# A change to a kernel

A Trainium2 kernel in raw Bass. Each change is traced through the code before it is run; then its result is given, and at the end why.

## The inputs

From the reference program:

~~~python
D_MODEL = 1024
BATCH = 1
SEQ = 1024
DEPTH = 2
CHUNK = 64
N_MIXERS = 2
EPS = 1e-6
RET_HEADS = 4
RET_QK_DIM = D_MODEL // RET_HEADS
RET_V_DIM = 2 * D_MODEL // RET_HEADS
RET_QK_WIDTH = RET_HEADS * RET_QK_DIM
RET_WIDTH = RET_HEADS * RET_V_DIM
ROPE_BASE = 10000.0
ATT_HEADS = 16
ATT_HEAD_DIM = 2 * D_MODEL // ATT_HEADS
ATT_WIDTH = ATT_HEADS * ATT_HEAD_DIM
LEFT_CHUNKS = 8
BAND = (LEFT_CHUNKS + 1) * CHUNK
MAX_REL = 2 * CHUNK
N_RET_LAYERS = (DEPTH + 1) // 2
N_ATT_LAYERS = DEPTH // 2
DEPTH_2 = 1
POOL_WINDOWS = (2, 4, 8, 16)
POOL_WIDTH = D_MODEL // 2
POOL_GROUP = POOL_WIDTH // len(POOL_WINDOWS)
N_HEADS = 8
QK_NOPE = 64
QK_ROPE = 32
QK_HEAD = QK_NOPE + QK_ROPE
V_HEAD = 64
ATTN_WIDTH = N_HEADS * V_HEAD
Q_LORA = D_MODEL // 4
KV_LORA = D_MODEL // 8
MIX_WIDTH = POOL_WIDTH + ATTN_WIDTH
IN_SPLITS = (POOL_WIDTH, POOL_WIDTH, Q_LORA, KV_LORA, QK_ROPE, ATTN_WIDTH)
IN_WIDTH = sum(IN_SPLITS)
ROPE_THETA = 10000.0
Q_BLOCK = 128
def setup_inputs(seed=0):
    out = dict(first_inputs(seed))
    for name, value in second_inputs(seed + 1).items():
        if name != "x":
            out[name + "_2"] = value
    return out
def setup_inputs(seed=0):
    import zlib
    import numpy as np
    out = dict(_drawn_inputs(seed))
    spreads = {}
    factors = {'att_q_g': 8.0,
     'att_k_g': 8.0,
     'att_rel_bias': 2.772,
     'ada_b_2': 6.256,
     'norm_g_2': 6.959,
     'pool_scale_2': 8.0,
     'g_q_lat_2': 8.0,
     'w_uq_2': 5.587,
     'g_kv_lat_2': 8.0,
     'g_qnorm_2': 8.0,
     'g_knorm_2': 8.0}
    for name, (base, spread) in spreads.items():
        noise = np.random.default_rng([zlib.crc32(name.encode()), seed]).standard_normal(out[name].shape)
        drawn = base * np.exp(spread * noise) if base else spread * noise
        out[name] = __import__('jax').numpy.asarray(drawn.astype(out[name].dtype))
    for name, factor in factors.items():
        out[name] = (out[name] * factor).astype(out[name].dtype)
    return out
~~~

## The kernel

This version passes the check below. Parts that the changes do not touch are left out, as marked.

~~~python
from contextlib import ExitStack
import math
import numpy as np
import concourse.bass as bass
from concourse import mybir
F32 = mybir.dt.float32
F32R = mybir.dt.float32r
I32 = mybir.dt.int32
ALU = mybir.AluOpType
ACT = mybir.ActivationFunctionType
AX = mybir.AxisListType
P = 128
D = 1024
S = 1024
NT = S // P
# ... lines 16 to 30 left out
LH, LQK, LNOPE, LROPE, LV = 8, 96, 64, 32, 64
# ... lines 32 to 61 left out
RING = 4
# ... lines 63 to 82 left out
WSLOTS, PRODUCT, OUT, UP = _ring()
# ... lines 84 to 98 left out
def raw_pair(l, p):
    order = (R11, R12, R22, R21)
    j = order[p % 4]
    if l < 2:
        return j, FIRST_BLOCK[l + 1] + 8 * l + p // 4 + 1
    return j, 48 + (1 if p % 4 < 3 else 0) + p // 4 + 1
def build_program(nc, t):
    with ExitStack() as ctx:
# ... lines 107 to 143 left out
        w_hi = place("w_hi", 128, [P, RING, 512], F32R)
        w_lo = place("w_lo", 136, [P, RING, 512], F32R)
# ... lines 146 to 214 left out
        l_t = [[[place(f"l_t{n}{k}{low}", at + 4 * low, [P, NT, P], F32R) for low in range(2)]
                for k, at in enumerate(row)] for n, row in enumerate(((96, 48), (112, 120)))]
        l_p = [place(f"l_p{n}", at, [P, S]) for n, at in enumerate((56, 108, 104))]
        l_pT = [[[place(f"l_pT{low}{n}{c}", at, [P, 4, 2 * P], F32R) for c, at in enumerate(row)]
                 for n, row in enumerate(rows)] for low, rows in enumerate((((144, 148), (152, 156)), ((160, 60), (196, 200))))]
        raw_mix = [place(f"raw_mix{j}", 4 * j, [P, 1024]) for j in range(4)]
        sb("arena", [P, ARENA * 256])
        ld = [sem(f"raw_in{j}") for j in range(5)]
        second_in = sem("second_in")
        w_rounded, w_split, w_used = sem("w_rounded"), sem("w_split"), sem("w_used")
# ... lines 225 to 274 left out
        def out_end(l, c):
            return OUT[l, c] + PAIRS[l] // 2
# ... lines 277 to 325 left out
        def w_source(n):
            kind = WSLOTS[n]
            if kind[0] == "P":
                _, s, i, j = kind
                nw = BLOCKS[s][3]
                if i == 0 and s - 1 in FIRST_BLOCK[0:3]:
                    return second_quad(s)[:, 2 * j:2 * j + 2]
                return raw_quad(SOURCE[i], s)[:, 2 * j:2 * j + 2]
            if kind[0] == "U":
                j, e = (R11, R12, R22)[kind[1] // 2], kind[1] % 2
            else:
                _, l, c, k = kind
                slot = c * (PAIRS[l] // 2) + k
                j, e = raw_pair(l, slot // 2)[0], slot % 2
                if l == 2:
                    return raw_mix[j][:, 512 * e:512 * e + 512]
            return raw[j][:, 512 * e:512 * e + 512]
        def w_ring(ring, n):
            kind = WSLOTS[n]
            if kind[0] == "U":
                if ring is w_lo:
                    return up_lo[kind[1] // 2][:, kind[1] % 2]
                return (w_hi if kind[1] < 4 else w_lo)[:, n % RING]
            if kind[0] == "P":
                nw = BLOCKS[kind[1]][3]
                return ring[:, n % RING].rearrange("p (k n) -> p k n", k=2)[:, :, 0:nw]
            return ring[:, n % RING]
# ... lines 353 to 365 left out
        def o_pair(tensors, l, a, kp):
            if l == 0:
                return tensors[a][:, kp // 2, 2 * (kp % 2):2 * (kp % 2) + 2]
            return tensors[a][:, 2 * kp:2 * kp + 2, :]
# ... lines 370 to 373 left out
        def o_split_count(l, a, kp):
            return O_SPLITS[l] + a * (PAIRS[l] // 4) + kp + 1
# ... lines 376 to 416 left out
        def l_head_half(h, k, c, low):
            return l_t[h % 2][k][low][0:LQK, 4 * c:4 * c + 4]
# ... lines 419 to 428 left out
        def _(sp):
            def load_raw(j, s):
# ... lines 431 to 433 left out
                sp.dma_start(raw_quad(j, s), t["w"][w0:w0 + 4, :, c0:c0 + nw].rearrange("k p n -> p k n"))\
                    .then_inc(ld[j], 16)
            def load_second(l):
                s = FIRST_BLOCK[l] + 1
                if l:
                    sp.wait_ge(w_used, out_end(l - 1, 3))
                nw, w0 = BLOCKS[s][3], BLOCKS[s][0]
                sp.dma_start(second_quad(s), t["w"][w0:w0 + 4, :, 0:nw].rearrange("k p n -> p k n")).then_inc(second_in, 16)
            def load_pair(l, p):
                j, _ = raw_pair(l, p)
                w0 = out_rows(l, p)
                sp.dma_start((raw_mix if l == 2 else raw)[j][:, :].rearrange("p (k n) -> p k n", k=2),
                             t["w"][w0:w0 + 2].rearrange("k p n -> p k n")).then_inc(ld[j], 16)
            def load_up(p):
                j, w0 = (R11, R12, R22)[p], MIX0 + 32 + (4, 0, 2)[p]
                sp.dma_start(raw[j][:, :].rearrange("p (k n) -> p k n", k=2),
                             t["w"][w0:w0 + 2].rearrange("k p n -> p k n")).then_inc(ld[j], 16)
            def next_pair(l, p):
                sp.wait_ge(w_split, OUT[l, 0] + 2 * (p - 4) + 2)
# ... lines 453 to 547 left out
            def out_loads(l, first_of_next):
# ... lines 549 to 565 left out
                if first_of_next is not None:
                    for j, p in ((R11, 4), (R12, 3), (R22, 2), (R21, 1)):
                        sp.wait_ge(w_split, OUT[l, 0] + 2 * (PAIRS[l] - p) + 2)
# ... lines 569 to 621 left out
            def r_after(i):
                sp.wait_ge(w_used, product_end(11, i))
# ... lines 624 to 655 left out
            if LAST > 0:
# ... lines 657 to 672 left out
                def a_after(i):
                    sp.wait_ge(w_used, product_end(27, i))
# ... lines 675 to 692 left out
                for h in range(1, AH):
                    if h + 1 < AH:
                        sp.wait_ge(a_max, NT * h)
                        a_load_bias(h + 1)
                    sp.wait_ge(a_odone, NT * h)
                    if h + 3 < AH:
                        a_load(h + 3)
                        for a in range(2):
                            a_load_g(h + 3, a)
                sp.wait_ge(a_sdone, NT * (AH - 1))
                gate_load(1)
                sp.wait_ge(a_odone, NT * AH)
                out_loads(1, FIRST_BLOCK[2] if LAST > 1 else None)
            if LAST > 1:
                def l_second():
                    in_memory(LAT)
                    sp.dma_start(l_lat[:, :, :], rows_of(LAT).rearrange("(m p) n -> p m n", p=P)).then_inc(l_latin, 16)
                def l_first():
                    in_memory(LU)
                    sp.wait_ge(n_turned, 48)
                    for n in range(4):
                        sp.dma_start(l_u[:, n, PAD:PAD + S], rows_of(LU)[n * P:(n + 1) * P, :]).then_inc(l_uin[n], 16)
                    sp.dma_start(l_pw[:, :, :], t["pool_w"]).then_inc(l_consts, 16)
                    sp.dma_start(l_edge[:, :, :, :], t["edge"]).then_inc(l_consts, 16)
                    sp.dma_start(st[:, 184:192].bitcast(I32), t["pos2"]).then_inc(l_consts, 16)
                    sp.dma_start(qk_rows[:, 0], t["g_qnorm"][LNOPE:].partition_broadcast(P)).then_inc(l_consts, 16)
                    sp.dma_start(qk_rows[:, 1], t["g_knorm"][LNOPE:].partition_broadcast(P)).then_inc(l_consts, 16)
                def l_after(i):
                    sp.wait_ge(w_used, product_end(31, i))
                    if i == 0:
                        sp.dma_start(cos2[:, :, :], t["inv2"].partition_broadcast(P)).then_inc(l_consts, 16)
                    if i == 5:
                        in_memory(LGP)
                        for a in range(2):
                            sp.dma_start(l_o[a][:, 0:4], rows_of(LGP)[:, 512 * a:512 * a + 512].rearrange(
                                "(g p) n -> p g n", p=P)).then_inc(l_gpin, 16)
                    if i == 6:
                        in_memory(LGA)
                        for a in range(2):
                            sp.dma_start(l_o[a][:, 4:8], rows_of(LGA)[:, 512 * a:512 * a + 512].rearrange(
                                "(g p) n -> p g n", p=P)).then_inc(l_gain, 16)
                projections(2, {29: l_first, 30: l_second}, l_after)
                sp.wait_ge(l_hturned, 4 * LH)
                for n in range(4):
                    load_pair(2, n)
                sp.wait_ge(l_odone, NT * LH // 2)
                gate_load(2)
                out_loads(2, None)
            sp.wait_ge(m_st, 16 * (14 if LAST else 9))
            for b in range(4):
                sp.wait_ge(x_saved[b], 16 * (2 * (LAST + 1) + 1))
# ... lines 744 to 750 stand in the diff
                pool.wait_ge(l_sq, NT + L_ROTATED[g][1])
                if g:
                    pool.wait_ge(l_kchain, 5 + NT - DVE_SCALED)
                x1, x2, ((cos1, sin1), (cos2_, sin2_)) = query_parts(g)
                t1, t2 = (l_scratch4[:, n, 0:L_ROTATED[g][1] - L_ROTATED[g][0]] for n in range(2))
                pool.tensor_tensor(t1, x1, sin1, ALU.mult)
                pool.tensor_tensor(t2, x2, sin2_, ALU.mult)
                pool.tensor_tensor(x1, x1, cos1, ALU.mult)
                pool.tensor_tensor(x2, x2, cos2_, ALU.mult).then_inc(l_kchain, 1)
                pool.wait_ge(l_kchain, 4 + 2 * g + NT - DVE_SCALED)
                pool.tensor_tensor(x1, x1, t2, ALU.subtract)
                pool.tensor_tensor(x2, x2, t1, ALU.add).then_inc(l_kchain, 1)
            def key_rotation():
                def chained(ins, n):
                    ins.then_inc(l_kchain, 1)
                    pool.wait_ge(l_kchain, n)
                pool.wait_ge(rope_tables, 4)
                pool.wait_ge(l_consts, 16 * 6)
                pool.wait_ge(l_latin, 16)
                pool.wait_ge(w_split, product_end(31, 3))
                for n in (1, 0):
                    for e in range(2):
                        row = qk_rows[:, n, e * HR:(e + 1) * HR].unsqueeze(1).to_broadcast([P, NT, HR])
                        for c, table in enumerate((cos2, sin2)):
                            ins = pool.tensor_tensor(l_tables_[:, n, e, c], table[:, :, :], row, ALU.mult)
                chained(ins, 1)
                x1, x2 = l_lat[:, :, QLAT + KVLAT:QLAT + KVLAT + HR], l_lat[:, :, QLAT + KVLAT + HR:]
                y1, y2 = l_kr[:, :, 0:HR], l_kr[:, :, HR:]
                (cos1, sin1), (cos2_, sin2_) = [[l_tables_[:, 1, e, c] for c in range(2)] for e in range(2)]
                pool.tensor_tensor(l_fr[:, 0], x1, sin1, ALU.mult)
                pool.tensor_tensor(l_fr[:, 1], x2, sin2_, ALU.mult)
                pool.tensor_tensor(y1, x1, cos1, ALU.mult)
                chained(pool.tensor_tensor(y2, x2, cos2_, ALU.mult), 2)
                pool.tensor_tensor(y1, y1, l_fr[:, 1], ALU.subtract)
                chained(pool.tensor_tensor(y2, y2, l_fr[:, 0], ALU.add), 3)
                pool.wait_ge(w_used, product_end(31, 4))
                pool.tensor_copy(l_k[:, :, :].rearrange("p m (h n) -> p m h n", h=LH)[:, :, :, LNOPE:],
                                 l_kr[:, :, :].unsqueeze(2).to_broadcast([P, NT, LH, LROPE])).then_inc(l_rcopied, 1)
            def l_gate(h, a, scaled):
                tile = l_o[a][l_rows(h), 4 + h // 2].rearrange("p (m n) -> p m n", m=NT)
                pool.wait_ge(l_gain, 32)
                pool.wait_ge(l_added, 2 * h + a + 1)
                pool.wait_ge(l_prob, scaled)
                pool.tensor_tensor(tile, l_half(h), tile, ALU.mult).then_inc(l_gated, 1)
                pool.wait_ge(l_gated, 2 * h + a + 1)
            def a_negative_bias(h):
                pool.wait_ge(a_biasin[h % 2], 16 * (h // 2 + 1))
                pool.tensor_scalar(a_bias[:, h % 2], a_bias[:, h % 2], -1.0, None, ALU.mult).then_inc(a_negated, 1)
            def a_normed(e):
                w = min(a_tile(e)[1] + 1, LEFT + 1) * P
                pool.wait_ge(a_rinv, e + 1)
                pool.tensor_tensor(a_p[:, e % 4, 0:w], a_p[:, e % 4, 0:w],
                                   st[:, 172 + e % 4:173 + e % 4].to_broadcast([P, w]), ALU.mult).then_inc(a_prob, 1)
            end = len(WSLOTS) if LAST == 2 else PRODUCT[FIRST_BLOCK[LAST + 1], 0]
            for n in range(end):
                if LAST > 0 and n == OUT[1, 0]:
                    for h in range(2):
                        a_negative_bias(h)
                    for e in range(AH * NT):
                        a_normed(e)
                        if e // NT and e // NT + 1 < AH and e % NT == 2:
                            a_negative_bias(e // NT + 1)
                        if 14 <= e < 18:
                            low(n + e - 14)
                if LAST == 2 and n == UP[2]:
                    key_rotation()
                if LAST == 2 and n == OUT[2, 0]:
                    pool.wait_ge(l_rcopied, 1)
                    for m in range(DVE_SCALED, NT):
                        pool.wait_ge(l_rr, m + 1)
                        scale_keys(pool, m).then_inc(l_kchain, 1)
                    for g in range(2):
                        queries(g)
                    for e in range(LH * NT):
                        pool.wait_ge(l_rinv, e + 1)
                        pool.tensor_tensor(l_p[e % 3][:, :], l_p[e % 3][:, :],
                                           st[:, 136 + e % 4:137 + e % 4].to_broadcast([P, S]), ALU.mult)\
                            .then_inc(l_prob, 1)
                        h, i = divmod(e, NT)
                        if h and i == 2:
# ... lines 831 to 838 stand in the diff
                if n - OUT[1, 0] not in range(4) and n - OUT[2, 0] not in range(4):
                    low(n)
        @block.tensor
        def _(pe):
            def product(out, a_hi_, a_lo_, b_hi_, b_lo_, first, last):
                pe.matmul(out, a_hi_, b_hi_, start=first, stop=False, skip_group_check=True)
                pe.matmul(out, a_hi_, b_lo_, start=False, stop=False, skip_group_check=True)
                return pe.matmul(out, a_lo_, b_hi_, start=False, stop=last, skip_group_check=True)
            def turn_half(l, a, tiles):
                pe.wait_ge(n_xn, 8 * l + 4 * a + 4)
                for k in tiles:
                    if turn_place(a, k) >= 4:
                        turned_evac(pe, l, a, (k + 4) % 8)
                    elif a:
                        turned_evac(pe, l, 0, k)
                    for b in range(4):
                        rows = x_first if l == 0 and a else xn
                        tr = pe.transpose(ps[:, 4 + k % 4, b * P:(b + 1) * P], rows[:, b, k * P:(k + 1) * P],
                                          ident[:, :])
                    tr.then_inc(n_turned, 1)
            def bank_wait(s, i):
                if s in FIRST_BLOCK[0:3]:
                    if i < 4 and s > 0:
                        pe.wait_ge(ev, evicted(s - 1, "c12"))
                    if i < 2 and s > 0:
                        pe.wait_ge(o_free, 16 * FIRST_BLOCK.index(s) - 4)
                    if i > 3:
                        pe.wait_ge(ev, evicted(s, ("c11", "u2", "c21")[i - 4]))
                    return
                if s - 1 in FIRST_BLOCK[0:3]:
                    if i in (0, 2):
                        pe.wait_ge(m1s_done, s if i == 0 else s + 1)
                    elif i in (1, 3, 4):
                        pe.wait_ge(ev, evicted(s - 1, {1: "u3", 3: "c12", 4: "v"}[i]))
                    else:
                        pe.wait_ge(ev, evicted(s, ("c11", "u2")[i - 5]))
                    return
                if s - 2 in FIRST_BLOCK[0:3] and i < 4:
                    pe.wait_ge(ev, evicted(s - 1, ("c21", "v", "c12", "u3")[i]))
                    if i == 3 and s - 1 in ADA_BLOCKS:
                        pe.wait_ge(m_row, ADA_BLOCKS.index(s - 1) + 1)
                    return
                if i < 4:
                    pe.wait_ge(ev, evicted(s - 1, ("c21", "u2", "c12", "v")[i]))
                if i == 1 and s - 1 in ADA_BLOCKS:
                    pe.wait_ge(m_row, ADA_BLOCKS.index(s - 1) + 1)
                if i == 4:
                    pe.wait_ge(m1s_done, s + 1)
                if i > 4:
                    pe.wait_ge(ev, evicted(s, "c11" if i == 5 else "u3"))
            def block_product(l, s, i):
# ... lines 890 to 893 left out
                for j in range(2):
# ... lines 895 to 898 left out
                    hi, lo = w_ring(w_hi, n), w_ring(w_lo, n)
                    for e in range(2):
# ... lines 901 to 907 left out
                        for b in range(2 if kind == "F" else 4):
                            cut = slice(b * P, (b + 1) * P)
                            if kind == "F":
                                mm = product(out[:, b], hi[:, e, cut], lo[:, e, cut], x_hi[v][:, k], x_lo[v][:, k],
                                             k == 0, k == 3)
                            else:
                                mm = product(out[:, b // 2, b % 2], x_hi[v][:, k, cut], x_lo[v][:, k, cut],
                                             hi[:, e], lo[:, e], k == 0 and b % 2 == 0, k == 3)
                    mm.then_inc(w_used, 1)
# ... lines 917 to 929 left out
            def outputs(l, between):
                half = PAIRS[l] // 2
                for q in range(4):
# ... lines 933 to 938 left out
                    for k, b in order:
                        n = OUT[l, q] + k
# ... lines 941 to 948 left out
                        mm = product(ps[:, 4 * (q % 2) + b], o_tiles(o_hi[l], l, a, k, b),
                                     o_tiles(o_lo[l], l, a, k, b), w_hi[:, n % RING], w_lo[:, n % RING],
                                     k == 0, k == half - 1)
                        if b == 3:
                            mm.then_inc(w_used, 1)
# ... lines 954 to 974 left out
            def a_scores(e):
# ... lines 976 to 982 left out
                hi, low = (k[:, :, :].rearrange("p m n -> p (m n)") for k in (a_khi[h % 4], a_klo[h % 2]))
                for c, end in ((0, 3 * P), (3 * P, width)) if width > 4 * P else ((0, width),):
                    mm = product(psf[:, base + c:base + end], a_qhi[h % 4][:, i], a_qlo[h % 2][:, i],
                                 hi[:, lo + c:lo + end], low[:, lo + c:lo + end], True, True)
# ... lines 987 to 1135 left out
            if LAST > 1:
# ... lines 1137 to 1167 left out
                for u in range(2 * NT):
# ... lines 1169 to 1178 left out
                    for c in range(2):
                        if u < NT:
                            n = UP[c]
                            mm = product(ps[:, bank + c], l_klhi[:, tok], l_kllo[:, tok], w_ring(w_hi, n),
                                         w_ring(w_lo, n), True, True)
                        else:
                            for k in range(2):
                                n = UP[2 + 2 * c + k]
                                mm = product(ps[:, bank + c, 0:384], l_qlhi[:, k, tok], l_qllo[:, k, tok],
                                             w_ring(w_hi, n)[:, 0:384], w_ring(w_lo, n)[:, 0:384], k == 0, k == 1)
                    if u == 2 * NT - 1:
                        mm.then_inc(w_used, 6)
# ... lines 1191 to 1226 left out
                def l_values(pair):
# ... lines 1228 to 1236 left out
                    for n in range(NT):
                        for low in range(2):
                            mm = pe.matmul(out, l_v[:, n, h].rearrange("p e n -> p (e n)"), l_pT[low][pair % 2][n // 4][:, n % 4],
                                           start=(n == 0 and low == 0), stop=(n == NT - 1 and low == 1),
                                           skip_group_check=True)
                    mm.then_inc(l_odone, 1)
                def l_first_outputs(b):
                    for k in range(L_FIRST):
                        pe.wait_ge(w_split, OUT[2, 0] + k + 1)
                        pe.wait_ge(o_split, o_split_count(2, 0, k // 2))
                        mm = product(ps[:, b], o_tiles(o_hi[2], 2, 0, k, b), o_tiles(o_lo[2], 2, 0, k, b),
                                     w_hi[:, (OUT[2, 0] + k) % RING], w_lo[:, (OUT[2, 0] + k) % RING], k == 0, False)
                        if b == 3:
                            mm.then_inc(w_used, 1)
# ... lines 1251 to 1278 left out
        def _(act):
# ... lines 1280 to 1284 left out
            def hi(n):
                kind = WSLOTS[n]
                if kind[0] == "P":
                    _, s, i, j = kind
                    if i == 0 and s - 1 in FIRST_BLOCK[0:3]:
                        if j == 0:
                            act.wait_ge(second_in, 16 * (FIRST_BLOCK.index(s - 1) + 1))
                    elif j == 0 and i in (0, 1, 6):
                        act.wait_ge(ld[SOURCE[i]], 16 * raw_load(SOURCE[i], s))
                    elif j == 0:
                        act.wait_ge(sums_done, 4 * s + {2: 4, 3: 3, 4: 2, 5: 1}[i])
                elif kind[0] == "U":
                    if kind[1] % 2 == 0:
                        act.wait_ge(ld[(R11, R12, R22)[kind[1] // 2]], 16 * 49)
                else:
                    _, l, q, k = kind
                    slot = q * (PAIRS[l] // 2) + k
                    if slot % 2 == 0:
                        j, count = raw_pair(l, slot // 2)
                        act.wait_ge(ld[j], 16 * count)
                if kind[0] == "U":
                    act.wait_ge(w_used, min(n - RING + 1, UP[0]))
                elif n >= RING:
                    act.wait_ge(w_used, n - RING + 1)
                act.activation(w_ring(w_hi, n), w_source(n), ACT.Copy).then_inc(w_rounded, 1)
# ... lines 1310 to 1341 left out
            def o_round_pair(l, a, kp):
                if l == 0:
                    act.wait_ge(r_evac, NT * (kp // 2) + 4 * a + 4)
                    act.wait_ge(r_odone, NT * (3 if a == 0 and kp < 4 else 4))
                    if a:
                        act.wait_ge(r_sready, NT * RH)
                        act.wait_ge(r_turned, NT * RH)
                    for c in range(2):
                        at = 2 * kp + c
                        ins = act.activation(o_hi[0][a][:, at // 4, at % 4], o_raw[0][a][:, at // 4, at % 4], ACT.Identity,
                                             scale=gn_col[:, at:at + 1])
                    ins.then_inc(o_round, 1)
                    return
                elif l == 1:
                    act.wait_ge(a_gated, 4 * kp + 2 + a + 1)
                    if a or kp >= 5:
                        act.wait_ge(a_odone, NT * AH)
                else:
                    act.wait_ge(l_sdone, NT * (LH if a or kp >= 2 else LH - 1))
                    act.wait_ge(l_yready, 8)
                    if kp >= 2:
                        act.wait_ge(l_gated, 2 * (4 * kp - 5) + a + 1)
                act.activation(o_pair(o_hi[l], l, a, kp), o_pair(o_raw[l], l, a, kp), ACT.Copy).then_inc(o_round, 1)
            def m1s_copy(s):
                act.wait_ge(w_used, product_end(s, 0))
# ... lines 1367 to 1377 left out
            def product_slots(s, i):
                for j in range(2):
                    hi(PRODUCT[s, i] + j)
            def first_block(l):
# ... lines 1382 to 1385 left out
                hi(PRODUCT[s, 1])
                if l:
                    stats(l, 1, 3)
                hi(PRODUCT[s, 1] + 1)
# ... lines 1390 to 1396 left out
                hi(PRODUCT[s, 2])
                variant(l, "a22", 1)
                turned(l, 1, 0)
                hi(PRODUCT[s, 2] + 1)
# ... lines 1401 to 1409 left out
            def projections(l, meanwhile=None):
                first_block(l)
                first, end = FIRST_BLOCK[l] + 1, FIRST_BLOCK[l + 1]
                for s in range(first, end):
                    for i in range(7):
# ... lines 1415 to 1421 left out
                        elif l == 2:
                            for n in range(2):
                                hi(UP[n])
# ... lines 1425 to 1445 left out
            def outputs(l):
                half = PAIRS[l] // 2
                for x in range(RING if l < 2 else 2 * L_FIRST, 4 * half):
                    if x % 2 == 0 and O_EARLY[l] + (x - 4) // 2 < half // 2:
                        o_round_pair(l, 0, O_EARLY[l] + (x - 4) // 2)
                    if half <= x < 2 * half and x % 2 == 0:
                        o_round_pair(l, 1, (x - half) // 2)
# ... lines 1453 to 1462 left out
                    hi(OUT[l, 0] + x)
# ... lines 1464 to 1517 left out
            for e in range(RH * NT):
# ... lines 1519 to 1532 left out
                if 4 <= e < 8:
                    hi(OUT[0, 0] + e - 4)
                if 26 <= e < 26 + O_EARLY[0]:
                    o_round_pair(0, 0, e - 26)
            outputs(0)
            if LAST > 0:
# ... lines 1539 to 1569 left out
                for e in range(AH * NT):
# ... lines 1571 to 1576 left out
                    if 10 <= e < 14:
                        hi(OUT[1, 0] + e - 10)
                    if h % 2 == 0 and i == 5 and 4 <= h < 4 + 2 * O_EARLY[1]:
                        o_round_pair(1, 0, h // 2 - 2)
                outputs(1)
            if LAST > 1:
# ... lines 1583 to 1599 left out
                for n in range(2, 6):
                    hi(UP[n])
# ... lines 1602 to 1610 left out
                for u in range(2 * NT):
# ... lines 1612 to 1617 left out
                    if u == 2 * NT - 1:
                        act.wait_ge(w_used, UP[5] + 1)
# ... lines 1620 to 1631 left out
                                       ACT.Copy).then_inc(l_upfree, 1)
                    if u == 0:
                        for c in QUADS:
                            act.wait_ge(stored[c], 16 * 32)
                    if u < NT:
                        act.wait_ge(l_vhi, u + 1)
                    else:
                        act.wait_ge(l_upfree, u - NT + 1)
                    if u >= 2:
                        act.wait_ge(l_sums, 2 + u - 1)
                    if u < NT:
                        act.activation(l_square[u % 2][:, 0:LH * LNOPE].rearrange("p (h n) -> p h n", h=LH),
                                       l_k[:, m].rearrange("p (h n) -> p h n", h=LH)[:, :, 0:LNOPE], ACT.Square)\
                            .then_inc(l_sq, 1)
                    else:
                        act.activation(l_square[u % 2], l_q[:, m], ACT.Square).then_inc(l_sq, 1)
                    if u > 1:
                        l_root(u - 2)
                    if u == 2 * NT - 2:
                        for c in range(2):
                            l_head_turned(0, 1, c)
                l_head_turned(0, 0, 0)
                l_root(2 * NT - 2)
                l_root(2 * NT - 1)
                act.activation(st[:, 176:177], eps[:, 0:1], ACT.Exp)
                def l_exps(e):
                    h, i = divmod(e, NT)
                    act.wait_ge(l_max, e + 1)
                    act.activation(st[:, 132 + e % 4:133 + e % 4], st[:, 128 + e % 4:129 + e % 4], ACT.Copy,
                                   scale=qk_stats[:, 0, i, h:h + 1]).then_inc(l_neg, 1)
                    act.wait_ge(l_neg, e + 1)
                    if e >= 3:
                        act.wait_ge(l_pdone, 2 * (e - 3) + 2)
                    act.activation(l_p[e % 3][:, :], psf[:, (e % 2) * 1024:(e % 2) * 1024 + S], ACT.Exp,
                                   scale=qk_stats[:, 0, i, h:h + 1], bias=st[:, 132 + e % 4:133 + e % 4],
                                   accum_out=st[:, 136 + e % 4:137 + e % 4]).then_inc(l_exp, 1)
                def l_prob_turned(e):
                    for c in range(2):
                        act.wait_ge(l_pdone, 2 * e + c + 1)
                        if e >= 4:
                            act.wait_ge(l_odone, e // 2 - 1)
                        act.activation(l_pT[0][e // 2 % 2][c][:, :, e % 2 * P:e % 2 * P + P],
                                       ps[:, 4 + c].rearrange("p (m n) -> p m n", m=4), ACT.Copy).then_inc(l_phi, 1)
                def l_other_half(h, a):
                    act.wait_ge(l_odone, 4 * h + 2 * a + 2)
                    if h or a:
                        act.wait_ge(l_gated, 2 * h + a)
                    act.activation(l_half(h), ps[l_rows(h + 1), 6 + a].rearrange("p (m n) -> p m n", m=NT), ACT.Copy)\
                        .then_inc(l_half_ok, 1)
                l_exps(0)
                l_exps(1)
                for e in range(LH * NT):
# ... lines 1684 to 1691 stand in the diff
                        l_head_turned(h + 1, *L_HALVES[i])
                    l_prob_turned(e)
                    if e == 0:
# ... lines 1695 to 1705 stand in the diff
                    hi(OUT[2, 0] + k)
                l_other_half(LH - 1, 1)
                outputs(2)
        @block.vector
        def _(dve):
            links = [0]
            def link(ins):
                links[0] += 1
                ins.then_inc(chain, 1)
                dve.wait_ge(chain, links[0])
            def normalized(l, a, b):
                e = 8 * l + 4 * a + b
                r = n_st[:, 1, l, 4 * a + b:4 * a + b + 1]
                src = x_first if l == 0 and a else x_in
                dve.wait_ge(n_root, e + 1)
                link(dve.reciprocal(r, r))
                dst = x_first if l == 0 and a else xn
                dve.tensor_scalar(dst[:, b], src[:, b], r, None, ALU.mult).then_inc(n_xn, 1)
            def turned(l, a, k):
                dve.wait_ge(n_turned, 8 * half_of(l, a) + turn_place(a, k) + 1)
                dst = x_raw[("a11", "a12", "a21", "a22")[2 * a + k // 4]]
                dve.tensor_scalar(dst[:, k % 4], ps[:, 4 + k % 4], cols[:, l, 1, k:k + 1], cols[:, l, 0, k:k + 1],
                                  ALU.mult, ALU.add).then_inc(n_dve, 1)
            def variant_low(l, v, c):
                dve.wait_ge(x_round, split_count(l, v, c))
                sl = slice(2 * c, 2 * c + 2)
                dve.tensor_tensor(x_lo[v][:, sl], x_raw[v][:, sl], x_hi[v][:, sl].bitcast(F32), ALU.subtract)\
                    .then_inc(x_split, 1)
            def operand_sum(l, v, c):
                left, op, right = {"s1": ("a21", ALU.add, "a22"), "s2": ("s1", ALU.subtract, "a11"),
                                   "s3": ("a11", ALU.subtract, "a21"), "s4": ("a12", ALU.subtract, "s2")}[v]
                sl = slice(2 * c, 2 * c + 2)
                if v == "s1":
                    for k in (2 * c, 2 * c + 1, 2 * c + 4, 2 * c + 5):
                        turned_evac(dve, l, 1, k)
                else:
                    dve.wait_ge(x_sums, sum_count(l, v, c) - 1)
                dve.tensor_tensor(x_raw[v][:, sl], x_raw[left][:, sl], x_raw[right][:, sl], op).then_inc(x_sums, 1)
            def weight_sum(s, n):
                dst, left, right = WEIGHT_SUMS[n]
                dve.wait_ge(sums_done, 4 * s + n)
                if n == 0:
                    dve.wait_ge(ld[R11], 16 * raw_load(R11, s))
                    dve.wait_ge(ld[R12], 16 * raw_load(R12, s))
                    if s:
                        dve.wait_ge(w_split, product_end(s - 1, 5))
                if n == 1:
                    dve.wait_ge(ld[R22], 16 * raw_load(R22, s))
                if n == 2:
                    dve.wait_ge(w_split, product_end(s, 0))
                if n == 3:
# ... lines 1757 to 1759 left out
            def evict(s, what):
# ... lines 1761 to 1764 left out
                dve.wait_ge(w_used, product_end(s, i))
# ... lines 1766 to 1876 left out
            def output_tile(l, q, b):
# ... lines 1878 to 1880 left out
                if b == 3:
                    dve.wait_ge(w_used, out_end(l, q))
# ... lines 1883 to 1893 left out
            def o_split_pair(l, a, kp):
                dve.wait_ge(o_round, o_split_count(l, a, kp))
                if l == 0:
                    for c in range(2):
                        at = 2 * kp + c
                        ins = dve.scalar_tensor_tensor(
                            o_lo[0][a][:, at // 4, at % 4], o_raw[0][a][:, at // 4, at % 4], gn_col[:, at:at + 1],
                            o_hi[0][a][:, at // 4, at % 4].bitcast(F32), ALU.mult, ALU.subtract)
                    ins.then_inc(o_split, 1)
                    return
                dve.tensor_tensor(o_pair(o_lo[l], l, a, kp), o_pair(o_raw[l], l, a, kp),
                                  o_pair(o_hi[l], l, a, kp).bitcast(F32), ALU.subtract).then_inc(o_split, 1)
            def outputs(l):
# ... lines 1907 to 1912 left out
                for kp in range(O_EARLY[l], half):
                    o_split_pair(l, 0, kp)
                for b in range(4):
                    output_tile(l, 0, b)
                for kp in range(half):
                    o_split_pair(l, 1, kp)
# ... lines 1919 to 2072 left out
            for e in range(RH * NT):
# ... lines 2074 to 2087 left out
                if 26 <= e < 26 + O_EARLY[0]:
                    o_split_pair(0, 0, e - 26)
            r_gate(RH * NT - 1)
            outputs(0)
            if LAST > 0:
# ... lines 2093 to 2136 left out
                for e in range(AH * NT):
# ... lines 2138 to 2146 left out
                    if h % 2 == 1 and i == 3 and 5 <= h < 5 + 2 * O_EARLY[1]:
                        o_split_pair(1, 0, (h - 5) // 2)
# ... lines 2149 to 2151 left out
            if LAST > 1:
# ... lines 2153 to 2223 left out
                def lat_low(n):
                    dve.wait_ge(l_lhi, n + 1)
                    high, low = (l_qlhi[:, n - 1], l_qllo[:, n - 1]) if n else (l_klhi[:, :], l_kllo[:, :])
                    dve.scalar_tensor_tensor(low, psf[:, n * 1024:(n + 1) * 1024],
# ... lines 2228 to 2286 left out
                        dve.wait_ge(l_rcopied, 1)
                    if u == 2 * NT - 1:
                        for c in range(2):
                            l_head_low(0, 1, c)
                        l_head_low(0, 0, 0)
                    qk_sums(u)
                    if u > 1:
                        one_over(u - 2)
                dve.wait_ge(l_rr, 2 * NT - 2)
                def l_maxima(e):
                    h, i = divmod(e, NT)
                    dve.wait_ge(l_sdone, e + 1)
                    dve.tensor_reduce(st[:, 128 + e % 4:129 + e % 4], psf[:, (e % 2) * 1024:(e % 2) * 1024 + S],
                                      AX.X, ALU.max, negate=True).then_inc(l_max, 1)
                def l_inverse(e):
                    dve.wait_ge(l_exp, e + 1)
                    r = st[:, 136 + e % 4:137 + e % 4]
                    dve.reciprocal(r, r).then_inc(l_rinv, 1)
                def l_prob_low(e):
                    for c in range(2):
                        dve.wait_ge(l_phi, 2 * e + c + 1)
                        high, low = (l_pT[n][e // 2 % 2][c][:, :, e % 2 * P:e % 2 * P + P] for n in range(2))
                        dve.tensor_tensor(low, ps[:, 4 + c].rearrange("p (m n) -> p m n", m=4), high.bitcast(F32),
                                          ALU.subtract).then_inc(l_pevac, 1)
                def l_add(h, a):
                    dve.wait_ge(l_odone, 4 * h + 2 * a + 2)
                    dve.wait_ge(l_half_ok, 2 * h + a + 1)
                    dve.tensor_tensor(l_half(h), ps[l_rows(h), 6 + a].rearrange("p (m n) -> p m n", m=NT), l_half(h),
                                      ALU.add).then_inc(l_added, 1)
                for e in range(2):
                    l_maxima(e)
                for e in range(2):
                    l_inverse(e)
                    q_rope(e)
                one_over(2 * NT - 2)
                one_over(2 * NT - 1)
                dve.wait_ge(l_rr, 2 * NT)
                for e in range(LH * NT):
                    h, i = divmod(e, NT)
                    if h and i == 1:
                        l_add(h - 1, 1)
                    if i == 5:
                        l_add(h, 0)
                    if e + 2 < LH * NT:
                        l_maxima(e + 2)
                    if h + 1 < LH and i in L_HALVES:
                        l_head_low(h + 1, *L_HALVES[i])
                    l_prob_low(e)
                    if e == 0:
                        l_head_low(0, 0, 1)
                    if e + 2 < LH * NT:
# ... lines 2338 to 2347 stand in the diff
    f = {k: np.asarray(v) for k, v in inputs.items()}
    w = []
    def slots(m):
        w.extend(m.reshape(-1, P, 512))
    def halves(m):
        slots(m[:, :512])
        slots(m[:, 512:])
    wi, wo = f["ret_w_in"][0], f["ret_w_out"][0]
    for h in range(4):
        slots(wi[:, 2048 + 512 * h:2560 + 512 * h])
        slots(np.concatenate([wi[:, 256 * h:256 * h + 256], wi[:, 1024 + 256 * h:1280 + 256 * h]], 1))
        slots(wi[:, 4096 + 512 * h:4608 + 512 * h])
        halves(wo[512 * h:512 * h + 512])
    wi, wo = f["att_w_in"][0], f["att_w_out"][0]
    for g in range(4):
        for part in (2, 0, 1, 3):
            slots(wi[:, 2048 * part + 512 * g:2048 * part + 512 * g + 512])
        halves(wo[512 * g:512 * g + 512])
    wi = f["w_in_2"][0]
    slots(np.pad(wi[:, 1024:1440], ((0, 0), (0, 96))))
    slots(wi[:, 0:512])
    slots(wi[:, 512:1024])
    slots(wi[:, 1440:1952])
    uq = f["w_uq_2"][0]
    for c in range(2):
        slots(np.pad(uq[:, 384 * c:384 * c + 384], ((0, 0), (0, 128))))
    uk = f["w_ukv_2"][0]
    slots(uk[:, :512])
    slots(uk[:, 512:])
    w.extend([np.zeros((P, 512), np.float32)] * 2)
    halves(f["w_out_2"][0])
    w = np.stack(w)
    assert w.shape[0] == SLOTS, w.shape
    aw = np.concatenate([f["ada_w"], f["ada_w_2"]])
    ab = np.concatenate([f["ada_b"], f["ada_b_2"]])
    aw = aw.reshape(3, KD, P, PIECES, 512).transpose(0, 3, 2, 1, 4).reshape(18, P, KD, 512)
    bias = np.concatenate([ab.reshape(18, 1, 1, 512), np.zeros((18, P - 1, 1, 512), np.float32)], 1)
    ada = np.concatenate([aw, bias], 2)
    c1, c2 = f["c"].reshape(KD, P).T, f["c_2"].reshape(KD, P).T
    cond = np.stack([c1, c1, c1, c2, c2], 1)
    i = np.arange(0, 256, 2, dtype=np.float32)
    inv = (1.0 / (np.float32(10000.0) ** (i / np.float32(256.0)))).astype(np.float32)
    col = lambda v: v.reshape(-1, P).T
    nope = [np.concatenate([f[n][0, :LNOPE], np.ones(P - LNOPE, np.float32)])[:, None]
            for n in ("g_qnorm_2", "g_knorm_2")]
    gains = np.concatenate([col(f["att_q_g"]), col(f["att_k_g"]), col(inv), col(f["pool_scale_2"]),
                            col(f["g_q_lat_2"]), col(f["g_kv_lat_2"]), *nope, np.zeros((P, 4), np.float32)], 1)
    lg = np.log(1.0 - 2.0 ** (-5.0 - np.arange(4)))
    j, q = np.arange(P)[:, None], np.arange(P)[None, :]
    far = np.stack([q - j + P * n for n in range(NT - 1, 0, -1)])
    near = np.abs(q - j)[None]
# ... lines 2399 to 2432 left out
~~~

## The check

Each version is built for the chip and then run in the instruction-level simulator with its race detector on. The run must end, and the outputs must be finite and agree with the reference within bounds. A version can fail by a data race, a semaphore race, a deadlock, NaN or inf, wrong values, a read of memory that it has not written, or a refusal by the build. The simulator fills memory that was never written with NaN and refuses most reads of bytes that still belong to an earlier tile.

## Change 1, to the kernel above

~~~diff
--- before.py
+++ after.py
@@ -744,7 +744,7 @@
         @block.gpsimd
         def _(pool):
             def low(n):
-                pool.wait_ge(w_rounded, n + 1)
+                pool.wait_ge(w_rounded, OUT[2, 0] + RING if n in range(OUT[2, 0], OUT[2, 0] + RING) else n + 1)
                 pool.tensor_tensor(w_ring(w_lo, n), w_source(n), w_ring(w_hi, n).bitcast(F32), ALU.subtract)\
                     .then_inc(w_split, 1)
             def queries(g):
@@ -831,8 +831,8 @@
                             l_gate(h - 1, 1, e + 1)
                         if i == 6:
                             l_gate(h, 0, e + 1)
-                        if 58 <= e < 62:
-                            low(n + e - 58)
+                        for m in {59: (0,), 60: (1, 2), 61: (3,)}.get(e, ()):
+                            low(n + m)
                 if LAST == 2 and n == OUT[2, 0] + 6:
                     pool.wait_ge(w_split, OUT[2, 0] + 6)
                     l_gate(LH - 1, 1, LH * NT)
@@ -1684,8 +1684,6 @@
                     h, i = divmod(e, NT)
                     if h and i == 1:
                         l_other_half(h - 1, 1)
-                        if h == LH - 1:
-                            hi(OUT[2, 0])
                     if i == 5:
                         l_other_half(h, 0)
                     if h + 1 < LH and i in L_HALVES:
@@ -1695,11 +1693,11 @@
                         l_head_turned(0, 0, 1)
                     if e + 2 < LH * NT:
                         l_exps(e + 2)
-                    if 57 <= e < 60:
-                        hi(OUT[2, 0] + e - 56)
-                    if e in (55, 56):
-                        o_round_pair(2, 0, e - 55)
-                    if e == LH * NT - 2:
+                    if e in (58, 59):
+                        hi(OUT[2, 0] + e - 58)
+                    if e in (55, 57):
+                        o_round_pair(2, 0, (e - 55) // 2)
+                    if e == LH * NT - 1:
                         for kp in (2, 3):
                             o_round_pair(2, 0, kp)
                 for k in range(L_FIRST, 2 * L_FIRST):
@@ -2338,10 +2336,15 @@
                         l_inverse(e + 2)
                     if e in (56, 58):
                         o_split_pair(2, 0, (e - 56) // 2)
-                    if e == LH * NT - 2:
-                        for kp in (2, 3):
-                            o_split_pair(2, 0, kp)
+                    if e in (57, 59):
+                        n = OUT[2, 0] + 2 + (e - 57) // 2
+                        j, count = raw_pair(2, 1)
+                        dve.wait_ge(ld[j], 16 * count)
+                        dve.wait_ge(w_used, n - RING + 1)
+                        dve.tensor_copy(w_ring(w_hi, n), w_source(n)).then_inc(w_rounded, 1)
                 l_add(LH - 1, 1)
+                for kp in (2, 3):
+                    o_split_pair(2, 0, kp)
                 outputs(2)
 SCRATCH = {"sg": (512, 1024)}
 def lay_out(inputs):
~~~

### Trace

1. Hunks in order.
 - `low(n)` (GpSimd): for the four slots OUT..OUT+3 (OUT for `OUT[2, 0]`), the `w_rounded` wait becomes OUT+RING = OUT+4. Other slots keep n+1.
 - GpSimd loop: lows move from e=58..61, one each, to e=59 (slot 0), e=60 (1, 2), e=61 (3).
 - ScalarE: `hi(OUT[2, 0])` at h=7, i=1 is removed. `hi` for OUT and OUT+1 comes at e=58, 59; `hi` for OUT+2 and OUT+3 is gone. `o_round_pair(2,0,1)` moves from e=56 to 57, kp 2 and 3 from e=62 to 63.
 - VectorE: new copies of slots OUT+2 and OUT+3 into `w_hi` at e=57, 59, incrementing `w_rounded`. `o_split_pair(2,0,2/3)` moves behind `l_add(LH - 1, 1)`.

2. Is every slot still produced once? ScalarE: e=58 gives OUT, e=59 gives OUT+1. VectorE: e=57 gives n = OUT+2+0, e=59 gives OUT+2+1 = OUT+3. Then `for k in range(L_FIRST, 2 * L_FIRST)`. `L_FIRST` is not printed, but the earlier code rounded exactly OUT..OUT+3 in the loop and continued at `L_FIRST`, so it is 4. GpSimd lows are 0; 1, 2; 3: each once and ascending, so `w_split` keeps its meaning.

3. `w_rounded` now has two incrementing engines. Can a wait be met by the wrong increment?
 - Waits below OUT+1: `low(n)` for n<OUT runs on GpSimd before its e loop. VectorE at e=57 has passed `l_prob_low(57)`, which waits `l_phi`, then ScalarE `l_pdone`, whose transposes take probabilities scaled by that GpSimd loop. The PE wait on `l_prob` is unprinted; the direct chain is `l_add(6, 1)` → `l_half_ok` → `l_gated`. Both point backwards to GpSimd work after those lows.
 - The wait OUT+4: four increments, two ScalarE and two VectorE, in any order. Could a fifth, `hi(OUT+4)`, arrive before a VectorE one and fill the count? `hi(OUT+4)` has `act.wait_ge(w_used, n - RING + 1)` = OUT+1. That increment is in `l_first_outputs`, behind `pe.wait_ge(w_split, OUT[2, 0] + k + 1)`, k=0: OUT+1. It needs `low(OUT)`, which itself waits OUT+4. So the fifth increment cannot precede the fourth.
 - The wait OUT+5 at `low(OUT+4)`: the first four are already in; only ScalarE increments remain, in FIFO order. The constant OUT+RING makes it sound; n+1 would not have been.

4. Does VectorE read the source after its load? `raw_pair(2, 1)`: order[1] = R12, count 48+1+0+1 = 50, so `ld[R12]` ≥ 800. `hi` for slot 2 used `raw_pair(l, 2//2)`, the same pair. `w_source` for OUT+2 takes slot 2, j=R12, e=0, `raw_mix[R12][:, 0:512]`; OUT+3 takes columns 512:1024. Both halves come from the one `load_pair(2, 1)`, and the wait is repeated in both trips. For OUT, `hi` keeps its own `ld[R11]` wait since slot 0 is even.

5. Is the destination free? n=OUT+2 waits `w_used` OUT-1, n=OUT+3 waits OUT. `mm.then_inc(w_used, 6)` brings the UP slots in one step, and ScalarE waits `UP[5] + 1` there. With UP being the last six slots before OUT, ring places (OUT+2)%4 and (OUT+3)%4 were held in `w_hi` by UP[0] and UP[1], read before that step. UP[4] and UP[5] live in `w_lo` at the very places `low(OUT+2)` and `low(OUT+3)` write; GpSimd's order behind the PE reads goes through VectorE's `w_used` wait and then `w_rounded` OUT+4. Closed.

6. Readers and reuse. PE reads `w_hi` at OUT+2 after `w_split` OUT+3, hence after a low that waited all four roundings. The reload of `raw_mix[R12]`, pair 5, waits in `next_pair`: `w_split` ≥ OUT+2·1+2 = OUT+4, after the VectorE reads too. `hi(OUT+6)` overwrites place (OUT+2)%4 after `w_used` OUT+3. No access is loose.

7. Is the copy legal and equal in value? `tensor_copy` takes fp32 SBUF to `w_hi` in F32R, SBUF, [128, 512] on both sides. VectorE already writes F32R tiles (`x_lo`, `o_lo`) from fp32 arithmetic. The low part is source minus the stored high, so a last-bit rounding difference against ScalarE is absorbed. The port pair shared with GpSimd costs time only: the Trainium skill's SBUF page describes an exclusive lock, not a hazard.

8. Can GpSimd's new stop at e=59 close a cycle? It stands after the scaling of e=59 (`l_prob` 60). It needs the ends of ScalarE and VectorE iteration 59.
 - ScalarE 59: `l_prob_turned(59)` wants `l_pdone` 120, i.e. probability 59, already scaled. `l_exps(61)` wants `l_max` 62 and `l_pdone` 118.
 - VectorE 59: `l_maxima(61)` wants `l_sdone` 62; `l_prob_low(59)` wants `l_phi` 120; `l_inverse(61)` wants `l_exp` 62 from ScalarE 59, issued before `hi(OUT+1)`.
 - PE's order is left out. Could scores 61 lie behind the transposes of 60? Those overwrite banks 4 and 5, which VectorE frees in `l_prob_low(59)`, itself behind `l_maxima(61)`; that would already have hung. So nothing needs `l_prob` 61.
 - VectorE 57's `ld` wait: the loads are issued after `l_hturned` 32, all heads turned during h=6. No dependence on later work.

9. GpSimd e=60, 61: the count is already met, so `low` passes. e=62: `l_gate(7, 0, 63)` wants `l_added` 15, from VectorE `l_add(7, 0)` at e=61, with `l_half_ok` 15 from ScalarE e=61 (`l_odone` 30, `l_gated` 14; gate (6,1) was at e=58). Free.

10. Moved roundings. kp=1 at ScalarE 57, its split at VectorE 58: waits `o_round`, met. kp=2, 3 at ScalarE 63: `l_sdone` 64, `l_gated` 7 and 15; the fifteenth is the gate at e=62. Fine.

11. Do the delayed splits of kp 2, 3 starve anything before `l_add(7, 1)`? That add wants `l_odone` 32 and `l_half_ok` 16. ScalarE gives the latter after `hi(OUT+7)`, which wants `w_used` OUT+4, from `l_first_outputs(3)`: k=0..3, `k // 2` = 0, 1, so splits 0 and 1 only (VectorE e=56, 58). `hi(OUT+8)` in `outputs(2)` wants OUT+5 and so split 2, but comes after `l_other_half(7, 1)`. GpSimd's `l_gate(7, 1)` at OUT+6 wants `w_split` OUT+6 (its own) and `l_added` 16. No loop. The o_split order stays 0, 1, 2, 3, so `o_split_count` still holds.

12. Names: `raw_pair`, `w_ring`, `w_source`, `ld`, `w_used`, `w_rounded` are visible to VectorE's block. `n`, `j`, `count` become locals there; printed inner functions carry their own `n`. `m` in the GpSimd loop is only a loop variable.

13. Weighing: the riskiest access is the second incrementer of `w_rounded`, closed by the OUT+RING wait together with `hi(OUT+4)` held behind `w_used` OUT+1. The remaining doubt is the unprinted PE order and any unprinted `w_rounded` wait. The forecast is that the version will pass.

Verdict before the run: it passes the check (chance of passing: 84 in 100).

### Result

The version passed the check. It also gave the right result on a Trainium2 chip.

## Why change 1 passed

A near version failed with a data race:

~~~text
RaceCondition: Single-core race (core 0)
READ(w_lo) without proper synchronization with prior op WRITE(w_lo) which is Pool instruction #842, but this READ is only synchronized with Pool instructions through #841.
Prior Instruction I-3258 :  PL TensorTensor wait:S[w_rounded]>=586 out=[dt.float32r@w_lo_set:[[2048, 128], [1, 512]]] in=[dt.float32@raw_mix1_set:[[1024, 128], [1, 512]], dt.float32@w_hi_set:[[2048, 128], [1, 512]]] op=AluOpType.subtract  update:S[w_split]++1
[cut]
~~~

From that version to this one:

~~~diff
--- before.py
+++ after.py
@@ -832,8 +832,6 @@
                         if i == 6:
                             l_gate(h, 0, e + 1)
-                        if 59 <= e < 62:
-                            low(n + e - 59)
-                        if e == 60:
-                            low(n + 3)
+                        for m in {59: (0,), 60: (1, 2), 61: (3,)}.get(e, ()):
+                            low(n + m)
                 if LAST == 2 and n == OUT[2, 0] + 6:
                     pool.wait_ge(w_split, OUT[2, 0] + 6)
~~~

Rule, from the code: `w_split` only counts, so PE's `pe.wait_ge(w_split, OUT[2, 0] + k + 1)` stands for slot k only if the lows are issued in slot order.

The passing schedule `{59: (0,), 60: (1, 2), 61: (3,)}` issues 0, 1, 2, 3. At k=2 the count OUT+3 therefore includes slot 2's own subtraction.

The near version issued slot 0 at e=59, slots 1 and 3 at e=60, and slot 2 at e=61. Slot 3's increment brought the count to OUT+3, enough for PE's wait at k=2, before slot 2's `w_lo` was written, so that wait did not cover slot 2's write.

The message fits. Its writer waits `S[w_rounded]>=586`, which is OUT+RING, so OUT is 582, and it reads `raw_mix1`, likely pair 1, which holds slots 2 and 3. #842 is likely `low(OUT+2)`, with #841 the scaling of e=61 just before it. The reader is cut from the message; likely it is the `w_lo` matmul in `l_first_outputs`.

The new VectorE increments of `w_rounded` stay sound because all four lows wait OUT+4, and `hi(OUT+4)` needs `w_used` OUT+1, which PE gives only after `low(OUT)`.

The trace in hindsight. The forecast was right. Step 2 decided it for the line the near run tests: "each once and ascending, so `w_split` keeps its meaning". Step 3 closed the other main risk, the second incrementer of `w_rounded`, which step 13 ranked above slot order. Step 2 inferred `L_FIRST` as 4, step 5 took UP as the last six slots before OUT, and steps 3 and 8 leaned on unprinted PE order. The pass settles the doubts of step 13 about PE order and unseen `w_rounded` waits for this build; the chip result was also right.

To carry over. When instructions that increment one counting semaphore are rescheduled, list their issue order and check that each consumer's threshold still includes the write it reads. If a second engine begins to increment the counter, check that every wait needs all the increments that could be swapped.
